# A change to a kernel

A Trainium2 kernel in Tile. Each change is traced through the code before it is run; then its result is given, and at the end why.

## The inputs

From the reference program:

~~~python
D_MODEL = 1024
BATCH = 1
SEQ = 256
DEPTH = 2
N_MIXERS = 2
GRID_W = 64
Q_BLOCK = 128
EPS = 1e-6
A_HEAD_DIM = 64
A_N_HEADS = D_MODEL // (2 * A_HEAD_DIM)
A_ROT = A_HEAD_DIM // 4
ROPE_THETA_1D = 500000.0
B_HEAD_DIM = 128
B_N_HEADS = D_MODEL // B_HEAD_DIM
B_N_KV = max(1, B_N_HEADS // 4)
B_GROUP = B_N_HEADS // B_N_KV
ROPE_THETA_AXIAL = 10000.0
D_FF = -(-8 * D_MODEL // (3 * 256)) * 256
N_A_LAYERS = (DEPTH + 1) // 2
N_B_LAYERS = DEPTH // 2
DEPTH_2 = 1
GMLP_WIDTH = 768
GMLP_GROUPS = 4
GMLP_GROUP_DIM = GMLP_WIDTH // GMLP_GROUPS
GMLP_CHUNK = 128
HEAD_DIM = 64
HEADS_PER_GROUP = 4
DILATED_GROUPS = ((128, 1), (512, 4), (2048, 16))
N_ATTN_GROUPS = 3
N_ATTN_HEADS = N_ATTN_GROUPS * HEADS_PER_GROUP
ATTN_WIDTH = N_ATTN_HEADS * HEAD_DIM
ATTN_OUT_WIDTH = HEADS_PER_GROUP * HEAD_DIM
ATTN_BLOCK = 128
ROPE_THETA = 500000.0
ROT_DIM = HEAD_DIM // 4
N_BRANCHES = 2
IN_WIDTH = 2 * GMLP_WIDTH + 3 * ATTN_WIDTH + N_BRANCHES * D_MODEL
D_FF_2 = 2816
def setup_inputs(seed=0):
    out = dict(first_inputs(seed))
    for name, value in second_inputs(seed + 1).items():
        if name != "x":
            out[name + "_2"] = value
    return out
def setup_inputs(seed=0):
    import zlib
    import numpy as np
    out = dict(_drawn_inputs(seed))
    spreads = {}
    factors = {'ada_b': 2.785,
     'norm1_g': 8.0,
     'norm2_g': 5.829,
     'a_lam_q1': 3.585,
     'a_lam_k1': 8.0,
     'a_lam_q2': 8.0,
     'a_subln_g': 8.0,
     'b_qnorm_g': 8.0,
     'b_knorm_g': 8.0,
     'mix_norm_g_2': 4.736,
     'gmlp_norm_g_2': 8.0,
     'ffn_norm_g_2': 10.926,
     'conv_b_2': 31.464,
     'final_norm_g_2': 8.064}
    for name, (base, spread) in spreads.items():
        noise = np.random.default_rng([zlib.crc32(name.encode()), seed]).standard_normal(out[name].shape)
        drawn = base * np.exp(spread * noise) if base else spread * noise
        out[name] = __import__('jax').numpy.asarray(drawn.astype(out[name].dtype))
    for name, factor in factors.items():
        out[name] = (out[name] * factor).astype(out[name].dtype)
    return out
~~~

## The kernel

This version passes the check below. Parts that the changes do not touch are left out, as marked.

~~~python
import math
from contextlib import ExitStack
import numpy as np
import concourse.bass as bass
import concourse.tile as tile
from concourse import mybir
from concourse._compat import with_exitstack
F32 = mybir.dt.float32
F32R = mybir.dt.float32r
I32 = mybir.dt.int32
AF = mybir.ActivationFunctionType
ALU = mybir.AluOpType
AX = mybir.AxisListType
PSUM = bass.MemoryType.PSUM
S = 256
UN = 1024
RB = 10
LIFT = 0
TM = 2
LAG = (2, 1, 1)
PACE0 = 1.0
RATE0 = 1.2
EXTRA = 7
HOLD = 4
SPLIT = 5
PRE = 4
D = 1024
KC = 8
FC = 22
EPS = 1e-6
EPS2 = EPS * EPS
PI_LO = float(np.nextafter(np.float32(math.pi), np.float32(0)))
NEG = -1e30
COLS = {}
# ... lines 35 to 42 left out
NCOL = _n
ROWS = {}
# ... lines 45 to 48 left out
NROW = _n
CONS = {}
# ... lines 51 to 54 left out
NCON = _n
class Stream:
    def __init__(self, tc, nc, units, whole, raw_p, hi_p, lo_p, rb, ahead):
        self.whole = whole
        self.tc, self.nc, self.units = tc, nc, units
        self.hold = []
        self.raw_p, self.hi_p, self.lo_p = raw_p, hi_p, lo_p
        self.rb, self.ahead = rb, ahead
        self.ndma = 0
        self.nconv = 0
        self.raw, self.hi, self.lo = {}, {}, {}
        self.cur = -1
    def dma(self, upto):
        while self.ndma <= min(upto, len(self.units) - 1):
            j = self.ndma
            ap = self.units[j]
            n = ap.shape[1]
            t = self.raw_p.tile([128, UN], F32, tag="raw", name="raw")
            self.last_dma = self.nc.sync.dma_start(out=t[:, :n], in_=ap)
            self.raw[j] = t
            self.ndma += 1
    def conv(self, upto, prefetch=True):
        while self.nconv <= min(upto, len(self.units) - 1):
# ... lines 78 to 85 left out
            hi = self.hi[j] = self.hi_p.tile([128, UN], F32R, tag="hi", name="hi")
            lo = self.lo[j] = self.lo_p.tile([128, UN], F32R, tag="lo", name="lo")
# ... lines 88 to 93 left out
    def behind(self):
        st = ExitStack()
        for i in self.hold:
            st.enter_context(self.tc.issue_after(i))
        return st
    def next_raw(self, ahead=None, prefetch=True):
        self.cur += 1
        self.conv(self.cur + (self.ahead if ahead is None else ahead), prefetch)
        return self.raw.pop(self.cur)
    def next(self, ahead=None):
        self.cur += 1
        self.conv(self.cur + (self.ahead if ahead is None else ahead))
        return self.hi.pop(self.cur), self.lo.pop(self.cur)
class Lane:
    def __init__(self, tc, width, lift=0):
        self.tc, self.width, self.lift = tc, width, lift
        self.pace, self.credit = 1.0, 0.0
        self.wait, self.act, self.done = [], [], set()
    def step(self, gen):
        with self.tc.high_priority(offset=min(self.lift, self.tc.cur_priority)) if self.lift else ExitStack():
            next(gen)
    def add(self, gen, deps=(), front=False):
        key = object()
        self.wait.insert(0 if front else len(self.wait), (key, gen, deps))
        return key
    def tick(self):
# ... lines 120 to 139 left out
    def busy(self):
        return bool(self.wait or self.act)
    def finish(self, keys):
        while not all(k in self.done for k in keys):
            self.tick()
@with_exitstack
def fused_blocks_kernel(ctx, tc, A, out):
    nc = tc.nc
    V, SC, T, G = nc.vector, nc.scalar, nc.tensor, nc.gpsimd
    uid = iter(range(1000))
    def pool(name, bufs=1, **kw):
        return ctx.enter_context(tc.tile_pool(name=name, bufs=bufs, **kw))
# ... lines 152 to 161 left out
    class Phase:
        def __init__(self):
            self.st = ExitStack()
            self.pools = {}
        def __enter__(self):
            return self
        def __exit__(self, *a):
            return self.st.__exit__(*a)
        def tile(self, shape, dt, tag, bufs=1):
            if tag not in self.pools:
                self.pools[tag] = self.st.enter_context(tc.tile_pool(name=f"ph_{tag}_{next(uid)}", bufs=bufs))
            return self.pools[tag].tile(shape, dt, tag=tag, name=tag)
    def mmb():
        return mm_p.tile([128, 512], F32, tag="mm", name="mm")
    def atb():
        return at_p.tile([128, 512], F32, tag="at", name="at")
    def scb():
        return sc_p.tile([128, 512], F32, tag="sc", name="sc")
    def f32(ap):
        return ap.bitcast(F32)
    units = []
    whole = set(range(2 * SPLIT))
    def add_units(name, part=None, first_whole=False):
        ap = A[name]
        if first_whole:
            whole.update((len(units), len(units) + 1))
        for i in part or range(ap.shape[0]):
            if ap.shape[2] <= UN:
                units.append(ap[i])
                continue
            o = 0
            for k in (8, 7, 7):
                units.append(ap[i, :, o:o + k * 128])
                o += k * 128
# ... lines 196 to 213 left out
    W = Stream(tc, nc, units, whole, raw_p, hi_p, lo_p, RB, 3)
    cb = cst.tile([128, D], F32, name="cb")
    nc.sync.dma_start(out=cb, in_=A["c"].broadcast_to([128, D]))
    cols = cst.tile([128, NCOL], F32, name="cols")
    SC.dma_start(out=cols, in_=A["cols"])
    x = per.tile([128, KC, S], F32, name="x")
    for i in range(0, KC, 4):
        nc.sync.dma_start(out=x[:, i:i + 4], in_=A["x"][:, i:i + 4])
    pos = cst.tile([128, 2], I32, name="pos")
    cons = cst.tile([128, NCON], F32, name="cons")
    rows = cst.tile([128, NROW], F32, name="rows")
    def late_inputs():
        nc.sync.dma_start(out=cons, in_=A["cons"])
        nc.sync.dma_start(out=rows, in_=A["rows"].broadcast_to([128, NROW]))
        nc.sync.dma_start(out=pos, in_=A["pos"])
    def col(name, i=0, n=None):
        o, w = COLS[name]
        return cols[:, o + i:o + (w if n is None else i + n)]
    def row(name):
        o, w = ROWS[name]
        return rows[:, o:o + w]
    def con(name):
        o, w = CONS[name]
        return cons[:, o:o + w]
    ident = con("ident")
    onesD = cst.tile([128, 128], F32, name="onesD")
    V.memset(onesD, 1.0 / D)
    epsc = cst.tile([128, 1], F32, name="epsc")
    V.memset(epsc, EPS)
    eps2c = cst.tile([128, 1], F32, name="eps2c")
    V.memset(eps2c, EPS2)
    epsD = cst.tile([128, 128], F32, name="epsD")
    V.memset(epsD, EPS / D)
    mod = [cst.tile([128, 48], F32, name=f"mod{i}") for i in range(2)]
    ada_raw = {}
    early = ctx.enter_context(ExitStack())
    ada_p = early.enter_context(tc.tile_pool(name="adap", bufs=6))
    def ada_dma(l, u):
        t = ada_p.tile([128, D], F32, tag="ada", name="ada")
        with tc.issue_after(W.last_dma.ins) if W.ndma else ExitStack():
            nc.sync.dma_start(out=t, in_=A[f"ada{l}"][u])
        ada_raw[l, u] = t
    def ada_dot(l, u):
        w = ada_raw.pop((l, u))
        with tc.issue_after(W.last_lo.ins) if hasattr(W, "last_lo") else ExitStack(), W.behind():
            V.tensor_tensor_reduce(
                out=w, in0=w, in1=cb, scale=1.0, scalar=0.0, op0=ALU.mult, op1=ALU.add,
                accum_out=mod[l][:, u:u + 1],
            )
    adab = [col("adab0"), col("adab1")]
    modv = [cst.tile([128, 48], F32, name=f"modv{i}") for i in range(2)]
    def pair(t, base):
        return t[:, base:base + 16].rearrange("p (k two) -> p k two", two=2)
    def mod_shift_scale(l, base, g, k0, n):
        m, b, v = pair(mod[l], base), pair(adab[l], base), pair(modv[l], base)
        ks = slice(k0, k0 + n)
        V.tensor_tensor(v[:, ks, :], m[:, ks, :], b[:, ks, :], op=ALU.add)
        V.scalar_tensor_tensor(v[:, ks, 1], v[:, ks, 1], 1.0, g[:, ks], op0=ALU.add, op1=ALU.mult)
    def mod_gate(l, base, n=8):
        V.tensor_tensor(modv[l][:, base:base + n], mod[l][:, base:base + n], adab[l][:, base:base + n], op=ALU.add)
    def scale_col(l, base, k):
        return modv[l][:, base + 2 * k + 1:base + 2 * k + 2]
    def shift_col(l, base, k):
        return modv[l][:, base + 2 * k:base + 2 * k + 1]
    def gate_col(l, base, c):
        return modv[l][:, base + c:base + c + 1]
    tab = {"load": None, "used": []}
    def table(name):
        with ExitStack() as st:
            for i in tab["used"]:
                st.enter_context(tc.issue_after(i))
            tab["load"] = SC.preload_act_table_set(name).ins
        tab["used"] = [tab["load"]]
    def lut(*a, **k):
        with tc.issue_after(tab["load"]):
            i = SC.activation(*a, **k)
        tab["used"].append(i.ins)
        return i
    LNEXP, SILU, GELU, EXPTANH = "natural_log_exp_and_others", "silu_and_others", "gelu_and_others", "exp_and_others"
    def mm3(o, sh, sl, mh, ml, start, stop):
        T.matmul(o, lhsT=sh, rhs=mh, start=start, stop=False)
        T.matmul(o, lhsT=sh, rhs=ml, start=False, stop=False)
        T.matmul(o, lhsT=sl, rhs=mh, start=False, stop=stop)
    def rsqrt_refine(y, neg_half_a, tmp, out_y):
        V.tensor_tensor(tmp, y, y, op=ALU.mult)
        V.tensor_tensor(tmp, tmp, neg_half_a, op=ALU.mult)
        return V.scalar_tensor_tensor(out_y, tmp, 1.5, y, op0=ALU.add, op1=ALU.mult)
    hh = per.tile([128, KC, S], F32R, name="hh")
    hl = per.tile([128, KC, S], F32R, name="hl")
    xs = per.tile([128, KC, S + 1], F32, name="xs")
    nst = {}
    def square_into(key, c, scale=None):
        if not nst["pe"] and c in (0, KC - 1):
            sq = nrm.tile([128, S], F32, tag="acc" + key, name="acc", bufs=2)
        else:
            sq = sq_p.tile([128, S], F32, tag="sq", name="sq")
# ... lines 310 to 324 left out
    def sum_sq(terms):
        ss = atb()[:, :S]
        ms = [(w, sq) for w, key in terms for sq in nst[key]]
        for n, (w, sq) in enumerate(ms):
            T.matmul(ss, lhsT=w, rhs=sq, start=n == 0, stop=n == len(ms) - 1)
        return ss
    def rstd_from(ss, bias=None, out_tag="rs_o"):
        y = nrm.tile([128, S], F32, tag="rs_y", name="rs_y")
        a = nrm.tile([128, S], F32, tag="rs_a", name="rs_a")
        tmp = nrm.tile([128, S], F32, tag="rs_t", name="rs_t")
        o = nrm.tile([128, S], F32, tag=out_tag, name="rs_o", bufs=2 if out_tag == "accf" else 1)
        lut(y, ss, AF.Ln, bias=bias or epsc)
        lut(y, y, AF.Exp, scale=-0.5)
        V.tensor_scalar(a, ss, -0.5, -0.5 * (EPS2 if bias is eps2c else EPS), op0=ALU.mult, op1=ALU.add)
        rsqrt_refine(y, a, tmp, o)
        return o
    def scale_chunk(c, scale, shift):
        if scale is not None:
            SC.activation(xs[:, c, :S], x[:, c, :], AF.Copy, scale=scale(c))
        if shift is not None:
            SC.copy(xs[:, c, S:], shift(c))
    def update_x(c, ps, gate, scale=None, shift=None):
        if gate is None:
            V.tensor_tensor(x[:, c, :], ps, x[:, c, :], op=ALU.add)
        else:
            V.scalar_tensor_tensor(x[:, c, :], ps, gate, x[:, c, :], op0=ALU.mult, op1=ALU.add)
        square_into("m", c)
        scale_chunk(c, scale, shift)
    def normed(r, shift):
        for c in range(KC):
            t = sq_p.tile([128, S], F32, tag="sq", name="sq")
            V.tensor_tensor(t, xs[:, c, :S], r, op=ALU.mult)
            if shift is None:
                i = SC.copy(hh[:, c, :], t)
                j = V.tensor_tensor(hl[:, c, :], t, f32(hh[:, c, :]), op=ALU.subtract)
            else:
                i = SC.activation(hh[:, c, :], t, AF.Identity, bias=shift(c))
                j = V.scalar_tensor_tensor(hl[:, c, :], t, shift(c), f32(hh[:, c, :]), op0=ALU.add, op1=ALU.subtract)
            if c == HOLD:
                W.hold = [i.ins, j.ins]
    def finish_norm(shift, first=None):
        ss = nst["ss"] if nst["pe"] else sum_sq([(onesD, "m")])
        nst["pe"] = False
        r = rstd_from(ss)
        o = first(shift) if first else None
        normed(r, shift)
        return r, o
    att = Lane(tc, 4, LIFT)
    ada = Lane(tc, 1)
    rate = [1.0, 0.0]
    def tick():
        att.tick()
        rate[1] += rate[0]
        while rate[1] >= 1.0:
            rate[1] -= 1.0
            ada.tick()
    need = {}
    def ada_job(l, us, after):
        def g():
            for i, u in enumerate(us):
                for v in us[i:i + 4]:
                    if (l, v) not in ada_raw:
                        ada_dma(l, v)
                ada_dot(l, u)
                yield
            after()
        return g()
    def evac_rope(ph, bank, cc, ss_):
        tm = ph.tile([128, 2, 4, 64], F32, "tm", TM)
        b = bank.rearrange("p (t n e) -> p t n e", t=2, n=4)
        SC.copy(tm[:, :, :, 16:], b[:, :, :, 16:])
        ra = ph.tile([128, 2, 4, 16], F32, "ra")
        rb = ph.tile([128, 2, 4, 16], F32, "rb")
        cb_ = cc.unsqueeze(2).to_broadcast([128, 2, 4, 16])
        s1 = ss_[:, :, 0:8].unsqueeze(2).to_broadcast([128, 2, 4, 8])
        s2 = ss_[:, :, 8:16].unsqueeze(2).to_broadcast([128, 2, 4, 8])
        V.tensor_tensor(ra, b[:, :, :, 0:16], cb_, op=ALU.mult)
        V.tensor_tensor(rb[:, :, :, 0:8], b[:, :, :, 8:16], s1, op=ALU.mult)
        V.tensor_tensor(rb[:, :, :, 8:16], b[:, :, :, 0:8], s2, op=ALU.mult)
        V.tensor_tensor(
            tm[:, :, :, 0:16].rearrange("p t n e -> p (t n) e"),
            ra.rearrange("p t n e -> p (t n) e"), rb.rearrange("p t n e -> p (t n) e"), op=ALU.add,
        )
        return tm.rearrange("p t n e -> p t (n e)")
    def split_bank(bank, n, hi, lo):
        SC.copy(hi, bank[:, :n])
        V.tensor_tensor(lo, bank[:, :n], f32(hi), op=ALU.subtract)
    def trans2f(ph, tm, tag, bufs=2):
        bk = atb()
        for j in range(2):
            for t in range(2):
                T.transpose(bk[:, j * 256 + t * 128:j * 256 + t * 128 + 128], tm[:, t, j * 128:(j + 1) * 128], ident)
        o = ph.tile([128, 2, 256], F32, tag, bufs)
        SC.copy(o.rearrange("p j q -> p (j q)"), bk)
        return o
    def trans_wf(ph, p):
        bk = atb()
        for kt in range(2):
            for qt in range(2):
                T.transpose(bk[:, kt * 256 + qt * 128:kt * 256 + qt * 128 + 128], p[:, qt, kt * 128:kt * 128 + 128], ident)
        o = ph.tile([128, 2, 256], F32, "wT", 2)
        SC.copy(o.rearrange("p j q -> p (j q)"), bk)
        return o
    ropea_c = con("ropea")[:, 0:32].rearrange("p (t e) -> p t e", t=2)
    ropea_s = con("ropea")[:, 32:64].rearrange("p (t e) -> p t e", t=2)
    def proj_tok(bank):
        for u in range(2):
            wh, wl = W.next()
            w_h = wh.rearrange("p (k n) -> p k n", k=4)
            w_l = wl.rearrange("p (k n) -> p k n", k=4)
            for t in range(2):
                ts_ = slice(t * 128, t * 128 + 128)
                for k in range(4):
                    kk = 4 * u + k
                    mm3(bank[:, t * 256:t * 256 + 256], hh[:, kk, ts_], hl[:, kk, ts_], w_h[:, k], w_l[:, k],
                        kk == 0 and t == 0, kk == KC - 1 and t == 1)
            tick()
    def proj_feat(o, wh, wl, k0, kn, mh, ml, first, last):
        for k in range(kn):
            ks = slice(k * 128, k * 128 + 128)
            mm3(o, wh[:, ks], wl[:, ks], mh[:, k0 + k], ml[:, k0 + k], first and k == 0, last and k == kn - 1)
    def out_proj(oh, ol, hk, preps, l, gbase):
        acc = None
        held = []
        for h in range(8):
            if acc is None:
                att.finish(preps)
                acc = [mmb() for _ in range(4)]
            att.finish([hk[h]])
            wh, wl = W.next(ahead=3 if h < 6 else 8 - h)
            if h < 6:
                for c in range(KC):
                    cs = slice(c * 128, c * 128 + 128)
                    mm3(acc[c // 2][:, (c % 2) * 256:(c % 2) * 256 + 256], wh[:, cs], wl[:, cs], oh[:, h], ol[:, h], h == 0 and c % 2 == 0, False)
                tick()
            else:
                held.append((wh, wl))
        ada.finish([need[f"g1{l}"], need[f"s2{l}"]])
        rate[0] = 0.0
        nst["pe"] = True
        for b in range(4):
            for c in (2 * b, 2 * b + 1):
                cs = slice(c * 128, c * 128 + 128)
                for j in range(2):
                    wh, wl = held[j]
                    mm3(acc[b][:, (c % 2) * 256:(c % 2) * 256 + 256], wh[:, cs], wl[:, cs], oh[:, 6 + j], ol[:, 6 + j], False, j == 1 and c % 2 == 1)
            for c in (2 * b, 2 * b + 1):
                update_x(c, acc[b][:, (c % 2) * 256:(c % 2) * 256 + 256], gate_col(l, gbase, c),
                         lambda c: scale_col(l, 24, c), lambda c: shift_col(l, 24, c))
    def ffn_in_first(shift):
        n = S if shift is None else S + 1
        bs = mmb(), mmb()
        for u in range(2):
            w = W.next_raw().rearrange("p (k s n) -> p k s n", k=4, s=2)
            for k in range(4):
                kk = 4 * u + k
                for s in range(2):
                    T.matmul(bs[s][:, :n], lhsT=w[:, k, s], rhs=xs[:, kk, :n], start=kk == 0, stop=kk == KC - 1)
        return bs
# ... lines 484 to 511 left out
    def swiglu(shift, upd, needs):
        r, bs = finish_norm(shift, ffn_in_first)
        table(SILU)
        with Phase() as ph:
            ffh = ph.tile([128, FC, S], F32R, "ffh")
            ffl = ph.tile([128, FC, S], F32R, "ffl")
            for f in range(FC):
                sg = ph.tile([128, S], F32, "sg", 2)
                pr = ph.tile([128, S], F32, "pr", 2)
                if f == 0:
                    sh = ph.tile([128, 2], F32, "sh")
                    for b, o, z in zip(bs, (sg, pr), (sh[:, 0:1], sh[:, 1:2])):
                        SC.copy(z, b[:, S:S + 1])
                        V.tensor_tensor(o, b[:, :S], r, op=ALU.mult)
                    lut(sg, sg, AF.Silu, bias=sh[:, 0:1])
                    V.scalar_tensor_tensor(pr, pr, sh[:, 1:2], sg, op0=ALU.add, op1=ALU.mult)
                else:
                    b = ffn_in()
                    lut(sg, b[:, :S], AF.Silu)
                    V.tensor_tensor(pr, b[:, S:], sg, op=ALU.mult)
                SC.copy(ffh[:, f], pr)
                V.tensor_tensor(ffl[:, f], pr, f32(ffh[:, f]), op=ALU.subtract)
                tick()
            ada.finish([need[n] for n in needs])
            table(LNEXP)
            ffn_out(ffh, ffl, upd)
    cc2 = cst.tile([128, 2, 16], F32, name="cc2")
    ss2 = cst.tile([128, 2, 16], F32, name="ss2")
    def rope_tables():
        rp = cst.tile([128, 2, 16], F32, name="rp")
        rn = cst.tile([128, 2, 16], F32, name="rn")
        rh = cst.tile([128, 2, 16], F32R, name="rh")
        rl = cst.tile([128, 2, 16], F32, name="rl")
        rm = cst.tile([128, 2, 16], F32, name="rm")
        posf = cst.tile([128, 2], F32, name="posf")
# ... lines 547 to 573 left out
        V.tensor_tensor(rm, rm, rp, op=ALU.max)
# ... lines 575 to 581 left out
    def start_dma(k):
        if k < KC:
            ada_dma(0, 2 * k)
            ada_dma(0, 2 * k + 1)
            W.dma(2 * k + 1)
            if 1 <= k <= EXTRA:
                ada_dma(0, 15 + k)
# ... lines 589 to 593 left out
    def layer0():
        ph = Phase()
        banks = [b() for b in (atb, mmb, mmb, scb) * 2]
        for k in range(KC):
# ... lines 598 to 607 left out
            V.scalar_tensor_tensor(h, x[:, k, :], sc, r0, op0=ALU.mult, op1=ALU.mult)
            SC.activation(hh[:, k, :], h, AF.Identity, bias=sh)
            V.tensor_scalar(h, h, sh, None, op0=ALU.add)
            V.tensor_tensor(hl[:, k, :], h, f32(hh[:, k, :]), op=ALU.subtract)
            for g in range(2):
                split = k >= SPLIT
                w = W.next(ahead=0) if split else W.next_raw(0, False)
                for t in range(2):
                    ts_ = slice(t * 128, t * 128 + 128)
                    for j in range(4):
                        o = banks[4 * g + j][:, t * 256:t * 256 + 256]
                        js = slice(j * 256, j * 256 + 256)
                        a, z = k == 0 and t == 0, k == KC - 1 and t == 1
                        if split:
                            mm3(o, hh[:, k, ts_], hl[:, k, ts_], w[0][:, js], w[1][:, js], a, z)
                        else:
                            T.matmul(o, lhsT=xs[:, k, ts_], rhs=w[:, js], start=a, stop=z)
        for u in range(16, 16 + RB):
# ... lines 626 to 628 left out
        lamt = cst.tile([128, 8], F32, name="lamt")
        lj = cst.tile([128, 64], F32, name="lj")
        lrow = row("lam").rearrange("p (f e) -> p f e", f=4)
        for i in range(2):
            V.tensor_tensor_reduce(
                out=lj, in0=lrow[:, 2 * i], in1=lrow[:, 2 * i + 1], scale=1.0, scalar=0.0,
                op0=ALU.mult, op1=ALU.add, accum_out=lamt[:, i:i + 1],
            )
        LAM0 = 0.8 - 0.6 * math.exp(0.0)
        gsub = cst.tile([128, 1], F32, name="gsub")
        V.tensor_scalar(gsub, col("subg"), 1.0 - LAM0, None, op0=ALU.mult)
        lut(lamt[:, 2:4], lamt[:, 0:2], AF.Exp)
        V.tensor_tensor(lamt[:, 4:5], lamt[:, 3:4], lamt[:, 2:3], op=ALU.subtract)
        V.tensor_scalar(lamt[:, 5:6], lamt[:, 4:5], -LAM0, None, op0=ALU.add)
        neglam = lamt[:, 5:6]
        oh = ph.tile([128, 8, S], F32R, "oh")
        ol = ph.tile([128, 8, S], F32R, "ol")
        grp = {}
        vts = {}
        def prep_a(g, q, k):
            qt = evac_rope(ph, q, ropea_c, ropea_s)
            kt = evac_rope(ph, k, ropea_c, ropea_s)
            yield
            grp[g] = trans2f(ph, qt, "qT", 4), trans2f(ph, kt, "kT", 4)
        def prep_v(g, v):
            vts[g] = xs[:, 2 * g:2 * g + 2, :S]
            SC.copy(vts[g], v.rearrange("p (t e) -> p t e", t=2))
        def head_a(h):
            g, j = divmod(h, 2)
            qT, kT = grp[g]
            bks = [scb(), scb()]
            for qt in range(2):
                qs = slice(qt * 128, qt * 128 + 128)
                for c in range(2):
                    rs_ = slice(64 * c, 64 * c + 64)
                    T.matmul(bks[c][:, qt * 256:qt * 256 + 256], lhsT=qT[rs_, j, qs], rhs=kT[rs_, j], start=qt == 0, stop=qt == 1)
            st = ph.tile([128, 24], F32, "st", 4)
            p = ph.tile([128, 4, 256], F32, "p", 3)
            for c in range(2):
                V.tensor_reduce(st[:, 2 * c:2 * c + 2], bks[c].rearrange("p (q k) -> p q k", q=2), axis=AX.X, op=ALU.max)
            V.tensor_scalar(st[:, 4:8], st[:, 0:4], -0.125, None, op0=ALU.mult)
            for c in range(2):
                for qt in range(2):
                    i = 2 * c + qt
                    lut(p[:, i], bks[c][:, qt * 256:qt * 256 + 256], AF.Exp, bias=st[:, 4 + i:5 + i], scale=0.125,
                        accum_out=st[:, 8 + i:9 + i])
            V.reciprocal(st[:, 12:14], st[:, 10:12])
            V.scalar_tensor_tensor(st[:, 12:14], st[:, 12:14], neglam, st[:, 8:10], op0=ALU.mult, op1=ALU.mult)
            for qt in range(2):
                V.scalar_tensor_tensor(p[:, qt], p[:, 2 + qt], st[:, 12 + qt:13 + qt], p[:, qt], op0=ALU.mult, op1=ALU.add)
            V.scalar_tensor_tensor(st[:, 14:16], st[:, 8:10], EPS, st[:, 8:10], op0=ALU.mult, op1=ALU.mult)
            for _ in range(LAG[0]):
                yield
            wT = trans_wf(ph, p)
            for _ in range(LAG[1]):
                yield
            while g not in vts:
                yield
            vt = vts[g]
            av = atb()[:, :256].rearrange("p (t e) -> p t e", t=2)
            for qt in range(2):
                for kt in range(2):
                    T.matmul(av[:, qt], lhsT=wT[:, kt, qt * 128:qt * 128 + 128], rhs=vt[:, kt, j * 128:j * 128 + 128],
                             start=qt == 0 and kt == 0, stop=qt == 1 and kt == 1)
            ao = ph.tile([128, 2, 128], F32, "ao", 2)
            for qt in range(2):
                SC.activation(ao[:, qt], av[:, qt], AF.Square, accum_out=st[:, 16 + qt:17 + qt])
            V.scalar_tensor_tensor(st[:, 16:18], st[:, 16:18], 1.0 / 128, st[:, 14:16], op0=ALU.mult, op1=ALU.add)
            lut(st[:, 18:20], st[:, 16:18], AF.Ln)
            lut(st[:, 18:20], st[:, 18:20], AF.Exp, scale=-0.5)
            V.tensor_scalar(st[:, 16:18], st[:, 16:18], -0.5, None, op0=ALU.mult)
            rsqrt_refine(st[:, 18:20], st[:, 16:18], st[:, 20:22], st[:, 22:24])
            for qt in range(2):
                SC.activation(ao[:, qt], av[:, qt], AF.Copy, scale=st[:, 22 + qt:23 + qt])
            for _ in range(LAG[2]):
                yield
            bk = atb()[:, :S]
            for qt in range(2):
                T.transpose(bk[:, qt * 128:qt * 128 + 128], ao[:, qt], ident)
            SC.activation(oh[:, h, :], bk, AF.Copy, scale=gsub)
            V.scalar_tensor_tensor(ol[:, h, :], bk, gsub, f32(oh[:, h, :]), op0=ALU.mult, op1=ALU.subtract)
        gk = {}
        hk = {}
# ... lines 712 to 719 left out
        att.tick()
        need["g10"] = ada.add(ada_job(0, list(range(16 + EXTRA, 24)), lambda: mod_gate(0, 16)))
        need["s20"] = ada.add(ada_job(0, list(range(24, 40)), lambda: mod_shift_scale(0, 24, col("n2g0"), 0, 8)))
        rate[0] = RATE0
        for g in range(4):
# ... lines 725 to 727 left out
        with ph:
            out_proj(oh, ol, hk, [], 0, 16)
        att.pace = 1.0
    layer0()
    need["g20"] = ada.add(ada_job(0, list(range(40, 48)), lambda: mod_gate(0, 40)))
    need["s11"] = ada.add(ada_job(1, list(range(0, 16)), lambda: mod_shift_scale(1, 0, col("n1g1"), 0, 8)))
    need["g11"] = ada.add(ada_job(1, list(range(16, 24)), lambda: mod_gate(1, 16)))
    need["s21"] = ada.add(ada_job(1, list(range(24, 40)), lambda: mod_shift_scale(1, 24, col("n2g1"), 0, 8)))
    need["g21"] = ada.add(ada_job(1, list(range(40, 48)), lambda: mod_gate(1, 40)))
    rate[0] = 0.72
    swiglu(lambda c: shift_col(0, 24, c), lambda c, b: update_x(c, b, gate_col(0, 40, c), lambda c: scale_col(1, 0, c)),
           ("g20", "s11"))
    finish_norm(lambda c: shift_col(1, 0, c))
    rb_c = con("ropeb")[:, 0:256].rearrange("p (t r e) -> p t r e", t=2, r=2)
    rb_s = con("ropeb")[:, 256:512].rearrange("p (t r e) -> p t r e", t=2, r=2)
    def layer1(ph):
        def norm_rope(bank, g):
            b = bank.rearrange("p (t n e) -> p t n e", t=2, n=2)
            tm = ph.tile([128, 2, 2, 128], F32, "tm", 2)
            st = ph.tile([128, 16], F32, "st2", 3)
            sqj = ph.tile([128, 128], F32, "sqj")
            for t in range(2):
                for n in range(2):
                    i = 2 * t + n
                    SC.activation(sqj, b[:, t, n], AF.Square, accum_out=st[:, i:i + 1])
            V.tensor_scalar(st[:, 4:8], st[:, 0:4], 1.0 / 128, EPS, op0=ALU.mult, op1=ALU.add)
            lut(st[:, 8:12], st[:, 4:8], AF.Ln)
            lut(st[:, 8:12], st[:, 8:12], AF.Exp, scale=-0.5)
            V.tensor_scalar(st[:, 4:8], st[:, 4:8], -0.5, None, op0=ALU.mult)
            rsqrt_refine(st[:, 8:12], st[:, 4:8], st[:, 12:16], st[:, 0:4])
            for t in range(2):
                for n in range(2):
                    i = 2 * t + n
                    V.scalar_tensor_tensor(tm[:, t, n], b[:, t, n], st[:, i:i + 1], g, op0=ALU.mult, op1=ALU.mult)
            ra = ph.tile([128, 2, 2, 64], F32, "ra")
            rb = ph.tile([128, 2, 2, 64], F32, "rb")
            for t in range(2):
                v = tm[:, t].rearrange("p n (r e) -> p n r e", r=2)
                cc = rb_c[:, t].unsqueeze(1).to_broadcast([128, 2, 2, 64])
                s1 = rb_s[:, t, :, 0:32].unsqueeze(1).to_broadcast([128, 2, 2, 32])
                s2 = rb_s[:, t, :, 32:64].unsqueeze(1).to_broadcast([128, 2, 2, 32])
                V.tensor_tensor(ra, v, cc, op=ALU.mult)
                V.tensor_tensor(rb[:, :, :, 0:32], v[:, :, :, 32:64], s1, op=ALU.mult)
                V.tensor_tensor(rb[:, :, :, 32:64], v[:, :, :, 0:32], s2, op=ALU.mult)
                V.tensor_tensor(v, ra, rb, op=ALU.add)
            return tm.rearrange("p t n e -> p t (n e)")
        kv = {}
        grp = {}
        def prep_k(bank):
            kt = norm_rope(bank, row("kng"))
            yield
            kv["k"] = trans2f(ph, kt, "k1", 1)
        def prep_v(bank):
            kv["v"] = ph.tile([128, 2, 256], F32, "v1")
            SC.copy(kv["v"].rearrange("p t e -> p (t e)"), bank)
            yield
        def prep_q(g, bank):
            qt = norm_rope(bank, row("qng"))
            yield
            grp[g] = trans2f(ph, qt, "qT", 4)
        BS = 128 ** -0.5
        oh1 = ph.tile([128, 8, S], F32R, "oh")
        ol1 = ph.tile([128, 8, S], F32R, "ol")
        def head_b(h):
            g, j = divmod(h, 2)
            qT, kT, vt = grp[g], kv["k"], kv["v"]
            n = h // 4
            bk = scb()
            p = ph.tile([128, 2, 256], F32, "p", 3)
            st = ph.tile([128, 8], F32, "st", 4)
            for qt in range(2):
                T.matmul(bk[:, qt * 256:qt * 256 + 256], lhsT=qT[:, j, qt * 128:qt * 128 + 128], rhs=kT[:, n],
                         start=qt == 0, stop=qt == 1)
            V.tensor_reduce(st[:, 0:2], bk.rearrange("p (c k) -> p c k", c=2), axis=AX.X, op=ALU.max)
            V.tensor_scalar(st[:, 2:4], st[:, 0:2], -BS, None, op0=ALU.mult)
            for qt in range(2):
                lut(
                    p[:, qt], bk[:, qt * 256:qt * 256 + 256], AF.Exp, bias=st[:, 2 + qt:3 + qt], scale=BS,
                    accum_out=st[:, 4 + qt:5 + qt],
                )
            V.reciprocal(st[:, 6:8], st[:, 4:6])
            for qt in range(2):
                V.tensor_scalar(p[:, qt], p[:, qt], st[:, 6 + qt:7 + qt], None, op0=ALU.mult)
            yield
            wT = trans_wf(ph, p)
            yield
            av = atb()[:, :S]
            for kt in range(2):
                T.matmul(av, lhsT=vt[:, kt, n * 128:n * 128 + 128], rhs=wT[:, kt], start=kt == 0, stop=kt == 1)
            SC.copy(oh1[:, h, :], av)
            V.tensor_tensor(ol1[:, h, :], av, f32(oh1[:, h, :]), op=ALU.subtract)
        hk = {}
        qk_ = []
# ... lines 821 to 826 left out
        for g in range(4):
            b = mmb()
            proj_tok(b)
            q = att.add(prep_q(g, b), front=True)
            qk_.append(q)
            for j in range(2):
                hk[2 * g + j] = att.add(head_b(2 * g + j), (q, *kk))
        out_proj(oh1, ol1, hk, qk_, 1, 16)
    with Phase() as ph1:
        layer1(ph1)
    ada.add(rope_tables())
    rate[0] = 0.72
    gfm = cst.tile([128, 8], F32, name="gfm")
    V.tensor_tensor(gfm, col("fing"), col("mixg"), op=ALU.mult)
    def upd_final(c, b):
        xc = x[:, c, :]
        V.scalar_tensor_tensor(xc, b, gate_col(1, 40, c), xc, op0=ALU.mult, op1=ALU.add)
        square_into("m", c)
        square_into("f", c, scale=col("fing", c, 1))
        scale_chunk(c, lambda c: gfm[:, c:c + 1], None)
    swiglu(lambda c: shift_col(1, 24, c), upd_final, ("g21",))
    while ada.busy():
        ada.tick()
    early.close()
    mix = [(onesD, "f"), (epsD, "m")]
    r12 = rstd_from(sum_sq(mix), eps2c)
    rcol = cst.tile([128, 2], F32, name="rcol")
    mcol = atb()[:, 0:2]
    ms = [(w, sq, t) for w, key in mix for sq in nst[key] for t in range(2)]
    for n, (w, sq, t) in enumerate(ms):
        T.matmul(mcol[:, t:t + 1], lhsT=sq[:, t * 128:t * 128 + 128], rhs=w[:, 0:1], start=n == 0, stop=n == len(ms) - 1)
    rct = cst.tile([128, 6], F32, name="rct")
    lut(rct[:, 0:2], mcol, AF.Ln, bias=eps2c)
    lut(rct[:, 0:2], rct[:, 0:2], AF.Exp, scale=-0.5)
    V.tensor_scalar(rct[:, 2:4], mcol, -0.5, -0.5 * EPS2, op0=ALU.mult, op1=ALU.add)
    rsqrt_refine(rct[:, 0:2], rct[:, 2:4], rct[:, 4:6], rcol)
# ... lines 863 to 875 left out
    yah = ph2.tile([128, 6, S], F32R, "yah")
    yal = ph2.tile([128, 6, S], F32R, "yal")
    v2h = ph2.tile([128, 2, 768], F32R, "v2h")
    v2l = ph2.tile([128, 2, 768], F32R, "v2l")
    ybh = ph2.tile([128, 2, S], F32R, "ybh")
    ybl = ph2.tile([128, 2, S], F32R, "ybl")
    with Phase() as ph:
        wsm = ph.tile([128, 4, 128], F32, "wsm")
        wsh = ph.tile([128, 4, 128], F32R, "wsh")
        wsl = ph.tile([128, 4, 128], F32R, "wsl")
        gmg = ph.tile([128, 768], F32, "gmg")
        G.dma_start(out=wsm, in_=A["wsp"])
        G.dma_start(out=gmg, in_=A["gmg"].broadcast_to([128, 768]))
# ... lines 889 to 892 left out
        V.tensor_tensor(wsl, wsm, f32(wsh), op=ALU.subtract)
        vz = ph.tile([128, 2, 768], F32, "vz")
        uz = ph.tile([128, 2, 768], F32, "uz")
        vnh = ph.tile([128, 2, 768], F32R, "vnh")
        vnl = ph.tile([128, 2, 768], F32R, "vnl")
# ... lines 898 to 907 left out
        def spatial():
            st = ph.tile([128, 16], F32, "st2")
            sj = ph.tile([128, 768], F32, "sj")
# ... lines 911 to 943 left out
        for i in range(3):
            b = mmb()
            proj_tok(b)
            bs3 = b.rearrange("p (t n) -> p t n", t=2)
            vs = slice(i * 256, i * 256 + 256)
            SC.copy(v2h[:, :, vs], bs3)
            V.tensor_tensor(v2l[:, :, vs], bs3, f32(v2h[:, :, vs]), op=ALU.subtract)
        att.finish([sp])
    def attention2(ph):
        qk2 = {}
        masks = ph.tile([128, 1152], F32, "masks")
        G.dma_start(out=masks, in_=A["masks"])
        mask0, mask1 = masks[:, 0:384], masks[:, 384:1152]
        def prep_c(p, g, bank):
            tm = evac_rope(ph, bank, cc2, ss2)
            yield
            bk = atb()
            for j in range(2):
                for t in range(2):
                    T.transpose(bk[:, j * 256 + t * 128:j * 256 + t * 128 + 128], tm[:, t, j * 128:(j + 1) * 128], ident)
            hi = ph.tile([128, 512], F32R, f"c{g}h")
            lo = ph.tile([128, 512], F32R, f"c{g}l")
            split_bank(bk, 512, hi, lo)
            qk2[p, g] = hi.rearrange("p (j q) -> p j q", j=2), lo.rearrange("p (j q) -> p j q", j=2)
        def slot_c(s):
            p, j = divmod(s, 2)
            rs_ = slice(64 * j, 64 * j + 64)
            st = ph.tile([128, 16], F32, "st2", 2)
            e0 = ph.tile([128, 384], F32, "e0")
            e1 = ph.tile([128, 768], F32, "e1")
            b0 = scb()
            for g in range(3):
                hi, lo = qk2[p, g]
                mm3(b0[:, g * 128:g * 128 + 256], hi[rs_, 0, 0:128], lo[rs_, 0, 0:128], hi[rs_, 1], lo[rs_, 1], True, True)
            V.tensor_tensor_reduce(out=e0, in0=b0[:, :384], in1=mask0, scale=1.0, scalar=-3e38, op0=ALU.add, op1=ALU.max,
                                   accum_out=st[:, 0:1])
            b1 = scb()
            b2 = scb()
            for g in range(3):
                hi, lo = qk2[p, g]
                o = b1[:, g * 256:g * 256 + 256] if g < 2 else b2[:, :256]
                mm3(o, hi[rs_, 0, 128:256], lo[rs_, 0, 128:256], hi[rs_, 1], lo[rs_, 1], True, True)
            V.tensor_tensor_reduce(out=e1[:, :512], in0=b1, in1=mask1[:, :512], scale=1.0, scalar=-3e38, op0=ALU.add,
                                   op1=ALU.max, accum_out=st[:, 1:2])
            V.tensor_tensor_reduce(out=e1[:, 512:], in0=b2[:, :256], in1=mask1[:, 512:], scale=1.0, scalar=-3e38,
                                   op0=ALU.add, op1=ALU.max, accum_out=st[:, 2:3])
            V.tensor_tensor(st[:, 1:2], st[:, 1:2], st[:, 2:3], op=ALU.max)
            V.tensor_scalar(st[:, 2:4], st[:, 0:2], -0.125, None, op0=ALU.mult)
            lut(e0, e0, AF.Exp, bias=st[:, 2:3], scale=0.125, accum_out=st[:, 4:5])
            lut(e1, e1, AF.Exp, bias=st[:, 3:4], scale=0.125, accum_out=st[:, 5:6])
            V.reciprocal(st[:, 6:8], st[:, 4:6])
            V.tensor_scalar(e0, e0, st[:, 6:7], None, op0=ALU.mult)
            V.tensor_scalar(e1, e1, st[:, 7:8], None, op0=ALU.mult)
            yield
            for g in range(3):
                hi = ph.tile([128, 2, S], F32R, "wzh", 2)
                lo = ph.tile([128, 2, S], F32R, "wzl", 2)
                G.memset(f32(hi[:, 1, 0:128]), 0.0)
                G.memset(f32(lo[:, 1, 0:128]), 0.0)
                bk = atb()
                T.transpose(bk[:, 0:128], e0[:, g * 128:g * 128 + 128], ident)
                T.transpose(bk[:, 128:256], e1[:, g * 256:g * 256 + 128], ident)
                T.transpose(bk[:, 256:384], e1[:, g * 256 + 128:g * 256 + 256], ident)
                if g == 2:
                    att.done.add(("slot", s))
                SC.copy(hi[:, 0, :], bk[:, 0:256])
                SC.copy(hi[:, 1, 128:], bk[:, 256:384])
                V.tensor_tensor(lo[:, 0, :], bk[:, 0:256], f32(hi[:, 0, :]), op=ALU.subtract)
                V.tensor_tensor(lo[:, 1, 128:], bk[:, 256:384], f32(hi[:, 1, 128:]), op=ALU.subtract)
                yield
                if g == 0:
                    av = atb()[:64, :S]
                hd = g * 4 + s
                vs = slice(hd * 64, hd * 64 + 64)
                for kt in range(2):
                    a, z = g == 0 and kt == 0, g == 2 and kt == 1
                    T.matmul(av, lhsT=v2h[:, kt, vs], rhs=hi[:, kt], start=a, stop=False)
                    T.matmul(av, lhsT=v2h[:, kt, vs], rhs=lo[:, kt], start=False, stop=False)
                    T.matmul(av, lhsT=v2l[:, kt, vs], rhs=hi[:, kt], start=False, stop=z)
            SC.copy(ybh[rs_, p, :], av)
            V.tensor_tensor(ybl[rs_, p, :], av, f32(ybh[rs_, p, :]), op=ALU.subtract)
        att.done.add(("slot", -1))
        gts = ph.tile([128, 16, S], F32, "gts")
        prev = ()
        for p in range(2):
            kk = []
            for g in range(3):
                b = mmb()
                proj_tok(b)
                kk.append(att.add(prep_c(p, g, b), prev, front=True))
            prev = tuple(att.add(slot_c(s), (*kk, ("slot", s - 1))) for s in (2 * p, 2 * p + 1))
            for u in range(4 * p, 4 * p + 4):
                b = mmb()
                for s in range(2):
                    wh, wl = W.next()
                    proj_feat(b[:, s * 256:s * 256 + 256], wh, wl, 0, 8, hh, hl, True, True)
                    tick()
                lut(gts[:, 2 * u:2 * u + 2].rearrange("p a b -> p (a b)"), b, AF.Tanh, scale=0.5)
        while att.busy():
            att.tick()
        for c in range(KC):
            wh, wl = W.next()
            b = mmb()
            proj_feat(b[:, :256], wh, wl, 0, 6, yah, yal, True, True)
            proj_feat(b[:, 256:], wh[:, 768:], wl[:, 768:], 0, 2, ybh, ybl, True, True)
            mab = ph.tile([128, 2, S], F32, "tm", 2)
            ma, mb = mab[:, 0], mab[:, 1]
            V.scalar_tensor_tensor(ma, gts[:, c], 1.0, b[:, :256], op0=ALU.add, op1=ALU.mult)
            V.scalar_tensor_tensor(mb, gts[:, 8 + c], 1.0, b[:, 256:], op0=ALU.add, op1=ALU.mult)
            V.tensor_tensor(ma, ma, mb, op=ALU.add)
            SC.activation(hh[:, c], ma, AF.Copy, scale=0.5)
            V.scalar_tensor_tensor(hl[:, c], ma, 0.5, f32(hh[:, c]), op0=ALU.mult, op1=ALU.subtract)
            tick()
    with ph2:
# ... lines 1058 to 1060 left out
    for c in range(KC):
        wh, wl = W.next()
        b = atb()[:, :S]
        proj_feat(b, wh, wl, 0, 8, hh, hl, True, True)
        update_x(c, b, None, lambda c: col("ffng", c, 1))
        tick()
    rf, bf = finish_norm(None, ffn_in_first)
    with Phase() as ph:
        ffh = ph.tile([128, FC, S], F32R, "ffh")
        ffl = ph.tile([128, FC, S], F32R, "ffl")
        table(GELU)
        for f in range(FC):
            cv = ph.tile([128, S], F32, "sg", 2)
            pr = ph.tile([128, S], F32, "pr", 2)
            if f == 0:
                b = ph.tile([128, 2 * S], F32, "bf")
# ... lines 1077 to 1101 left out
    ada = f(i["ada_w"])
# ... lines 1103 to 1137 left out
    def kcols(w, starts):
        v = w.reshape(2, 4, 128, -1)
        u = np.stack([v[:, :, :, s:s + 256].transpose(0, 2, 1, 3) for s in starts])
        return f(u.reshape(2 * len(starts), 128, 1024))
# ... lines 1142 to 1147 left out
    def gate_up(w):
        v = w.reshape(2, 4, 128, 2, FC, 128)
        return f(v.transpose(4, 0, 2, 1, 3, 5).reshape(2 * FC, 128, 1024))
    def chunks(w):
        k = w.shape[0] // 128
        return f(w.reshape(k, 128, 8, 128).transpose(2, 1, 0, 3).reshape(8, 128, k * 128))
# ... lines 1154 to 1161 left out
    qk = np.stack([wq, wk], axis=3).transpose(0, 2, 1, 3, 4).reshape(D, 1536)
# ... lines 1163 to 1172 left out
def _masks():
    q, k = np.arange(S)[:, None], np.arange(S)[None, :]
    dist = q - k
    m = []
    for window, dil in ((128, 1), (512, 4), (2048, 16)):
        ok = (dist >= 0) & (dist % dil == 0) & (dist // dil <= window // dil)
        m.append(np.where(ok, 0.0, NEG))
    m0 = np.concatenate([a[:128, :128] for a in m], axis=1)
    m1 = np.concatenate([a[128:] for a in m], axis=1)
    return np.ascontiguousarray(np.concatenate([m0, m1], axis=1).astype(np.float32))
def _consts():
    c = {}
    c["ident"] = np.eye(128, dtype=np.float32)
    t = np.arange(S, dtype=np.float32)
    def angles(pos, half, theta):
        fr = np.float32(theta) ** (-np.arange(half, dtype=np.float32) / np.float32(half))
        a = (pos[:, None] * fr[None, :].astype(np.float32)).astype(np.float32).astype(np.float64)
        co, si = np.cos(a), np.sin(a)
        return np.concatenate([co, co], 1), np.concatenate([-si, si], 1)
# ... lines 1192 to 1201 left out
def kernel(**inputs):
# ... lines 1203 to 1207 left out
    aps = {
        n: nc.dram_tensor(f"in_{n}", a.shape, mybir.dt.from_np(a.dtype), kind="ExternalInput").ap()
        for n, a in arrays.items()
    }
    o = nc.dram_tensor("out_0", (128, KC, S), F32, kind="ExternalOutput").ap()
# ... lines 1213 to 1218 left out
~~~

## The check

Each version is built for the chip and then run in the instruction-level simulator with its race detector on. The run must end, and the outputs must be finite and agree with the reference within bounds. A version can fail by a data race, a semaphore race, a deadlock, NaN or inf, wrong values, a read of memory that it has not written, or a refusal by the build. The simulator fills memory that was never written with NaN and refuses most reads of bytes that still belong to an earlier tile. Tile gives a tile its slot at its first write; tiles of one tag take their slots in the order in which the code first writes them, while other ready work may be reordered; a deadlock over slots is found when the kernel is built.

## Change 1, to the kernel above

~~~diff
--- before.py
+++ after.py
@@ -409,13 +409,16 @@
     def split_bank(bank, n, hi, lo):
         SC.copy(hi, bank[:, :n])
         V.tensor_tensor(lo, bank[:, :n], f32(hi), op=ALU.subtract)
-    def trans2f(ph, tm, tag, bufs=2):
+    def trans2f(ph, tm, tag, bufs=2, scale=None):
         bk = atb()
         for j in range(2):
             for t in range(2):
                 T.transpose(bk[:, j * 256 + t * 128:j * 256 + t * 128 + 128], tm[:, t, j * 128:(j + 1) * 128], ident)
         o = ph.tile([128, 2, 256], F32, tag, bufs)
-        SC.copy(o.rearrange("p j q -> p (j q)"), bk)
+        if scale is None:
+            SC.copy(o.rearrange("p j q -> p (j q)"), bk)
+        else:
+            SC.activation(o.rearrange("p j q -> p (j q)"), bk, AF.Copy, scale=scale)
         return o
     def trans_wf(ph, p):
         bk = atb()
@@ -649,7 +652,7 @@
             qt = evac_rope(ph, q, ropea_c, ropea_s)
             kt = evac_rope(ph, k, ropea_c, ropea_s)
             yield
-            grp[g] = trans2f(ph, qt, "qT", 4), trans2f(ph, kt, "kT", 4)
+            grp[g] = trans2f(ph, qt, "qT", 4, 0.125), trans2f(ph, kt, "kT", 4)
         def prep_v(g, v):
             vts[g] = xs[:, 2 * g:2 * g + 2, :S]
             SC.copy(vts[g], v.rearrange("p (t e) -> p t e", t=2))
@@ -665,12 +668,12 @@
             st = ph.tile([128, 24], F32, "st", 4)
             p = ph.tile([128, 4, 256], F32, "p", 3)
             for c in range(2):
-                V.tensor_reduce(st[:, 2 * c:2 * c + 2], bks[c].rearrange("p (q k) -> p q k", q=2), axis=AX.X, op=ALU.max)
-            V.tensor_scalar(st[:, 4:8], st[:, 0:4], -0.125, None, op0=ALU.mult)
+                V.tensor_reduce(st[:, 2 * c:2 * c + 2], bks[c].rearrange("p (q k) -> p q k", q=2), axis=AX.X, op=ALU.max,
+                                negate=True)
             for c in range(2):
                 for qt in range(2):
                     i = 2 * c + qt
-                    lut(p[:, i], bks[c][:, qt * 256:qt * 256 + 256], AF.Exp, bias=st[:, 4 + i:5 + i], scale=0.125,
+                    lut(p[:, i], bks[c][:, qt * 256:qt * 256 + 256], AF.Exp, bias=st[:, i:i + 1],
                         accum_out=st[:, 8 + i:9 + i])
             V.reciprocal(st[:, 12:14], st[:, 10:12])
             V.scalar_tensor_tensor(st[:, 12:14], st[:, 12:14], neglam, st[:, 8:10], op0=ALU.mult, op1=ALU.mult)
@@ -734,14 +737,29 @@
     need["g11"] = ada.add(ada_job(1, list(range(16, 24)), lambda: mod_gate(1, 16)))
     need["s21"] = ada.add(ada_job(1, list(range(24, 40)), lambda: mod_shift_scale(1, 24, col("n2g1"), 0, 8)))
     need["g21"] = ada.add(ada_job(1, list(range(40, 48)), lambda: mod_gate(1, 40)))
+    ropeb = {"k": con("ropeb"), "q": early.enter_context(tc.tile_pool(name="ropeq", bufs=1)).tile([128, 512], F32, name="ropeq")}
+    def gain_tables():
+        for n in "qk":
+            g = row(n + "ng").rearrange("p (r e) -> p r e", r=2)
+            for t in range(2):
+                for half, o in enumerate((0, 256)):
+                    src = con("ropeb")[:, o + t * 128:o + t * 128 + 128].rearrange("p (r e) -> p r e", r=2)
+                    dst = ropeb[n][:, o + t * 128:o + t * 128 + 128].rearrange("p (r e) -> p r e", r=2)
+                    if half == 0:
+                        V.tensor_tensor(dst, src, g, op=ALU.mult)
+                    else:
+                        V.tensor_tensor(dst[:, :, 0:32], src[:, :, 0:32], g[:, :, 32:64], op=ALU.mult)
+                        V.tensor_tensor(dst[:, :, 32:64], src[:, :, 32:64], g[:, :, 0:32], op=ALU.mult)
+                yield
+    ada.add(gain_tables(), front=True)
     rate[0] = 0.72
     swiglu(lambda c: shift_col(0, 24, c), lambda c, b: update_x(c, b, gate_col(0, 40, c), lambda c: scale_col(1, 0, c)),
            ("g20", "s11"))
     finish_norm(lambda c: shift_col(1, 0, c))
-    rb_c = con("ropeb")[:, 0:256].rearrange("p (t r e) -> p t r e", t=2, r=2)
-    rb_s = con("ropeb")[:, 256:512].rearrange("p (t r e) -> p t r e", t=2, r=2)
     def layer1(ph):
-        def norm_rope(bank, g):
+        def norm_rope(bank, n):
+            rb_c = ropeb[n][:, 0:256].rearrange("p (t r e) -> p t r e", t=2, r=2)
+            rb_s = ropeb[n][:, 256:512].rearrange("p (t r e) -> p t r e", t=2, r=2)
             b = bank.rearrange("p (t n e) -> p t n e", t=2, n=2)
             tm = ph.tile([128, 2, 2, 128], F32, "tm", 2)
             st = ph.tile([128, 16], F32, "st2", 3)
@@ -758,7 +776,7 @@
             for t in range(2):
                 for n in range(2):
                     i = 2 * t + n
-                    V.scalar_tensor_tensor(tm[:, t, n], b[:, t, n], st[:, i:i + 1], g, op0=ALU.mult, op1=ALU.mult)
+                    SC.activation(tm[:, t, n], b[:, t, n], AF.Copy, scale=st[:, i:i + 1])
             ra = ph.tile([128, 2, 2, 64], F32, "ra")
             rb = ph.tile([128, 2, 2, 64], F32, "rb")
             for t in range(2):
@@ -774,7 +792,7 @@
         kv = {}
         grp = {}
         def prep_k(bank):
-            kt = norm_rope(bank, row("kng"))
+            kt = norm_rope(bank, "k")
             yield
             kv["k"] = trans2f(ph, kt, "k1", 1)
         def prep_v(bank):
@@ -782,7 +800,7 @@
             SC.copy(kv["v"].rearrange("p t e -> p (t e)"), bank)
             yield
         def prep_q(g, bank):
-            qt = norm_rope(bank, row("qng"))
+            qt = norm_rope(bank, "q")
             yield
             grp[g] = trans2f(ph, qt, "qT", 4)
         BS = 128 ** -0.5
@@ -807,7 +825,7 @@
                 )
             V.reciprocal(st[:, 6:8], st[:, 4:6])
             for qt in range(2):
-                V.tensor_scalar(p[:, qt], p[:, qt], st[:, 6 + qt:7 + qt], None, op0=ALU.mult)
+                SC.activation(p[:, qt], p[:, qt], AF.Copy, scale=st[:, 6 + qt:7 + qt])
             yield
             wT = trans_wf(ph, p)
             yield
@@ -996,30 +1014,23 @@
             V.tensor_scalar(e1, e1, st[:, 7:8], None, op0=ALU.mult)
             yield
             for g in range(3):
-                hi = ph.tile([128, 2, S], F32R, "wzh", 2)
-                lo = ph.tile([128, 2, S], F32R, "wzl", 2)
-                G.memset(f32(hi[:, 1, 0:128]), 0.0)
-                G.memset(f32(lo[:, 1, 0:128]), 0.0)
+                hi = ph.tile([128, 384], F32R, "wzh", 2)
+                lo = ph.tile([128, 384], F32R, "wzl", 2)
                 bk = atb()
                 T.transpose(bk[:, 0:128], e0[:, g * 128:g * 128 + 128], ident)
                 T.transpose(bk[:, 128:256], e1[:, g * 256:g * 256 + 128], ident)
                 T.transpose(bk[:, 256:384], e1[:, g * 256 + 128:g * 256 + 256], ident)
                 if g == 2:
                     att.done.add(("slot", s))
-                SC.copy(hi[:, 0, :], bk[:, 0:256])
-                SC.copy(hi[:, 1, 128:], bk[:, 256:384])
-                V.tensor_tensor(lo[:, 0, :], bk[:, 0:256], f32(hi[:, 0, :]), op=ALU.subtract)
-                V.tensor_tensor(lo[:, 1, 128:], bk[:, 256:384], f32(hi[:, 1, 128:]), op=ALU.subtract)
+                split_bank(bk, 384, hi, lo)
                 yield
                 if g == 0:
                     av = atb()[:64, :S]
                 hd = g * 4 + s
                 vs = slice(hd * 64, hd * 64 + 64)
                 for kt in range(2):
-                    a, z = g == 0 and kt == 0, g == 2 and kt == 1
-                    T.matmul(av, lhsT=v2h[:, kt, vs], rhs=hi[:, kt], start=a, stop=False)
-                    T.matmul(av, lhsT=v2h[:, kt, vs], rhs=lo[:, kt], start=False, stop=False)
-                    T.matmul(av, lhsT=v2l[:, kt, vs], rhs=hi[:, kt], start=False, stop=z)
+                    o, ws = (av, slice(0, 256)) if kt == 0 else (av[:, 128:], slice(256, 384))
+                    mm3(o, v2h[:, kt, vs], v2l[:, kt, vs], hi[:, ws], lo[:, ws], g == 0 and kt == 0, g == 2 and kt == 1)
             SC.copy(ybh[rs_, p, :], av)
             V.tensor_tensor(ybl[rs_, p, :], av, f32(ybh[rs_, p, :]), op=ALU.subtract)
         att.done.add(("slot", -1))
~~~

### Trace

1. Hunks.
- `trans2f`: optional `scale`; the evacuation of `bk` (tag "at") becomes an activation Copy.
- `prep_a`: "qT" is scaled by 0.125.
- `head_a`: the max is negated into `st[:, 0:4]`; Exp takes its bias from there and loses `scale`.
- New pool "ropeq" [128, 512] F32 on `early`; `gain_tables` on lane `ada` writes it and overwrites `con("ropeb")`.
- `norm_rope`: takes a name, reads `ropeb[n]`; `tm` is written by ScalarE without `g`.
- `prep_k`, `prep_q`: pass "k", "q".
- `head_b`: `p` is normalised on ScalarE.
- `slot_c`: "wzh", "wzl" shrink to [128, 384]; memsets go; `split_bank` and `mm3` into `av` (tag "at").

2. Scale in `head_a`. Before: exp(0.125·s − 0.125·max). After: `qT` holds 0.125·q, so `bks` holds s' = 0.125·s. A power of two scales fp32 without rounding. With `negate=True` the reduce leaves −max(s') in `st[:, 2c:2c+2]`. Is the bias column right? For c=0, qt=0, i=0; for c=1, qt=0, i=2; for c=1, qt=1, i=3. The reduce of `bks[c]` over "p q k" puts query half qt in column 2c+qt = i. Columns 4:8 are now unwritten. The remaining reads of `st` are 8:10, 10:12, 12:14, 14:16 and 16:24, so none touches them. The Trainium skill does not say whether `tensor_reduce` takes `negate`; this remains an open risk of a build refusal. If it negated the input, the bias would be −min and Exp could overflow. The second call `trans2f(ph, kt, "kT", 4)` passes no scale, so the factor is applied once.

3. Table state. The new `SC.activation(..., AF.Copy, ...)` calls bypass `lut`. Can one run under a set that lacks the function? The Trainium skill, "ScalarE: Activation LUTs", states that copy is present in every set. The operands are a PSUM or SBUF source, an fp32 SBUF destination, and an immediate or [128,1] scale, all forms an ACTIVATE takes.

4. `gain_tables`, by hand. `for n in "qk"` runs q first; `row("qng")` is 128 wide, giving g[r=2, e=64].
- Step 1 (q, t=0): ropeq[0:128] = cos·g; ropeq[256:384] in 32-wide halves.
- Step 2 (q, t=1): ropeq[128:256] and [384:512]. All 512 columns are now written.
- Steps 3 and 4 (k): the same ranges of `con("ropeb")`, with dst equal to src.

Could q read a table already multiplied by `kng`? One generator traces all q reads before the k writes, and Tile's write-after-read edge on `cons` holds that order. The in-place ops overlap exactly, element on element, and each column is multiplied once. All operands are SBUF from partition 0 on VectorE. `cons` and `rows` come from `late_inputs`, already consumed in `layer0` (`ident`, `row("lam")`).

5. Gain algebra. Old: v = b·rstd·g, out[0:32] = v[0:32]·cos + v[32:64]·s1, out[32:64] = v[32:64]·cos + v[0:32]·s2, per r. New: v = b·rstd. The cos table carries g at its own index. `rb[..., 0:32] = v[..., 32:64]·s1` needs g[32:64], and `dst[:, :, 0:32] = src[:, :, 0:32]·g[:, :, 32:64]` supplies it. The other half takes g[0:32], as `rb[..., 32:64]` needs. The layout "(t r e)" puts t at stride 128, matching `o + t * 128`. The products differ by rounding only.

6. Shadowed name. `norm_rope(bank, n)` reuses `n` in `for n in range(2)`. Is `ropeb[n]` read after the shadowing? `rb_c` and `rb_s` are formed on the first two lines, ahead of both loops, so the lookup sees "q" or "k".

7. Are the tables traced before `norm_rope` reads them? `ada.add(..., front=True)` puts the job first in `wait`. `out_proj` ended with `ada.finish` on "g10" and "s20", the only earlier printed jobs, so nothing is active; `rate[1]` is below 1. In `swiglu`, the 22 calls to `tick()` in the printed loop alone, at 0.72, give 15 or 16 lane ticks. The generator needs 4 steps plus one to end. The body of `Lane.tick` is left out. On the printed lines, a lane of width 1 reaches "g20" and "s11" only behind the front job, and `ada.finish` on both precedes `layer1`. The extra ticks delay the ada jobs. Each is still forced: "g20" and "s11" by `needs`, "g11" and "s21" in `out_proj`, "g21" in the second `swiglu`. `mod_gate` and `mod_shift_scale` therefore remain ahead of their readers.

8. Pool "ropeq". It opens on `early` after `layer0()`, whose `with ph:` has closed, so it sits above "adap". The later `Phase` pools open and close above it, and `early.close()` releases ropeq, then adap. The nesting is intact, and its last reader is in `layer1`. Growth is 512·4 = 2048 bytes per partition through both `swiglu` calls and `layer1`. The base pools are in lines left out, so the total cannot be formed. The pool is gone before `ph2` and `attention2`, where "wzh" and "wzl" shrink from 2×2048 to 2×1536 bytes each.

9. ScalarE neighbours in `norm_rope` and `head_b`. The copy into `tm[:, t, n]` reads `st[:, i]`, i = 0..3, which `rsqrt_refine(..., st[:, 0:4])` wrote on VectorE; Tile draws that edge. The bank is now read by ScalarE only, so no second engine reads it. "tm" has 2 slots. Its release needs the rope ops on VectorE and the transposes on TensorE, and those need an "at" bank that ScalarE evacuates. Could the third `tm` write block that evacuation? The first write of `tm` stands at the same trace point as before, and Tile places it only when a slot is free in its schedule, with the evacuation ahead of it. In `head_b`, the chain is Exp, `V.reciprocal`, then Copy in place, with no new tile and no cycle.

10. `slot_c`. The transposes fill `bk[:, 0:384]` in three blocks: keys 0:128 × queries 0:128, keys 0:128 × queries 128:256, and keys 128:256 × queries 128:256. `split_bank(bk, 384, hi, lo)` writes all 384 columns of both tiles. For kt=0, rhs `[0:256]` goes into `av` [64, 256]. For kt=1, rhs `[256:384]` goes into `av[:, 128:]`, 128 wide on both sides. The dropped part was `hi[:, 1, 0:128]`, which was all zeros.

Accumulation: at g=0, kt=0 the first matmul has `start=True` and writes columns 0:256 on partitions 0:63. The Trainium skill, "PSUM — Partial Sum Buffer", states that a matmul without that flag adds where the bit is set. At g=0, kt=1, g=1 and g=2, every matmul lands inside those columns with `start=False` and adds. The transposes of g=1 and g=2 use other live "at" tiles, hence other banks. The final matmul, the one with `stop`, covers columns 128:256 only; the same page gives that flag no effect on hardware. `mm3(o, v2h, v2l, hi, lo)` yields hi·hi, hi·lo, lo·hi, the same three terms as before. The removed memsets take with them only GpSimd waits on bytes that no longer exist.

11. Weighing. No printed line gives a fault that is certain. The open risks, in the order they would be met, are a refusal of `negate`, 2 KiB more SBUF, and a slot cycle from the shifted ada ticks, all at build. The riskiest new access is the read of `ropeb[n]` in `norm_rope` after the in-place overwrite. It is closed by the q-before-k order of `for n in "qk"` and by `ada.finish([need[n] for n in needs])` behind the front job. The version is expected to pass.

Verdict before the run: it passes the check (chance of passing: 77 in 100).

### Result

The version passed the check.

## Why change 1 passed

A near version read memory that it had not written, or went out of bounds:

~~~text
RuntimeError: Attempt to read data for sbuf tensor ropeq_1740 (id: 241) accessed memory that's potentially conflicting with
  - oh_601 (line 173, id: 105)
~~~

From that version to this one:

~~~diff
--- before.py
+++ after.py
@@ -752,5 +752,5 @@
                         V.tensor_tensor(dst[:, :, 32:64], src[:, :, 32:64], g[:, :, 0:32], op=ALU.mult)
                 yield
-    ada.add(gain_tables())
+    ada.add(gain_tables(), front=True)
     rate[0] = 0.72
     swiglu(lambda c: shift_col(0, 24, c), lambda c, b: update_x(c, b, gate_col(0, 40, c), lambda c: scale_col(1, 0, c)),
@@ -1015,8 +1015,6 @@
             yield
             for g in range(3):
-                hi = ph.tile([128, 2, S], F32R, "wzh", 2)
-                lo = ph.tile([128, 2, S], F32R, "wzl", 2)
-                G.memset(f32(hi[:, 1, 0:128]), 0.0)
-                G.memset(f32(lo[:, 1, 0:128]), 0.0)
+                hi = ph.tile([128, 384], F32R, "wzh", 2)
+                lo = ph.tile([128, 384], F32R, "wzl", 2)
                 bk = atb()
                 T.transpose(bk[:, 0:128], e0[:, g * 128:g * 128 + 128], ident)
@@ -1025,8 +1023,5 @@
                 if g == 2:
                     att.done.add(("slot", s))
-                SC.copy(hi[:, 0, :], bk[:, 0:256])
-                SC.copy(hi[:, 1, 128:], bk[:, 256:384])
-                V.tensor_tensor(lo[:, 0, :], bk[:, 0:256], f32(hi[:, 0, :]), op=ALU.subtract)
-                V.tensor_tensor(lo[:, 1, 128:], bk[:, 256:384], f32(hi[:, 1, 128:]), op=ALU.subtract)
+                split_bank(bk, 384, hi, lo)
                 yield
                 if g == 0:
@@ -1035,8 +1030,6 @@
                 vs = slice(hd * 64, hd * 64 + 64)
                 for kt in range(2):
-                    a, z = g == 0 and kt == 0, g == 2 and kt == 1
-                    T.matmul(av, lhsT=v2h[:, kt, vs], rhs=hi[:, kt], start=a, stop=False)
-                    T.matmul(av, lhsT=v2h[:, kt, vs], rhs=lo[:, kt], start=False, stop=False)
-                    T.matmul(av, lhsT=v2l[:, kt, vs], rhs=hi[:, kt], start=False, stop=z)
+                    o, ws = (av, slice(0, 256)) if kt == 0 else (av[:, 128:], slice(256, 384))
+                    mm3(o, v2h[:, kt, vs], v2l[:, kt, vs], hi[:, ws], lo[:, ws], g == 0 and kt == 0, g == 2 and kt == 1)
             SC.copy(ybh[rs_, p, :], av)
             V.tensor_tensor(ybl[rs_, p, :], av, f32(ybh[rs_, p, :]), op=ALU.subtract)
~~~

The weakest point was trace order: `gain_tables` must be stepped before `norm_rope` reads `ropeb[n]`. By the language's rule, dependencies follow the order in which the code issues accesses, so a read issued before its write waits on nothing.

`ada.add(gain_tables(), front=True)` puts the job ahead of "g20" and "s11". On a lane of width 1, `ada.finish([need[n] for n in needs])` in the first `swiglu` cannot return before its four steps are issued, and `layer1` comes later.

The near version had `ada.add(gain_tables())`, which queues the job behind "g20", "s11", "g11", "s21" and "g21". No `ada.finish` names it: `swiglu` forces the first two, and `out_proj` forces "g11" and "s21" after the `prep_q` calls. It also sets `rate[0] = 0.0`. Plain ticks would first have to pass the 32 steps of "g11", "s21" and "g21", and the run shows that they did not: `norm_rope(bank, "q")` read `ropeq` before its write. The `slot_c` lines of the diff do not touch `ropeq`. The message matches: `ropeq_1740` is read while its bytes belong to `oh_601`, likely the `oh` of the closed `layer0` phase. The refusal is the simulator's rule. On a chip the queries would be rotated by stale bytes, and the keys would lack `kng` (not run).

The q-before-k order of `for n in "qk"` keeps the query table free of `kng`.

The trace in hindsight. The forecast was right. Step 7 decided it: the front job on a lane of width 1 precedes "g20" and "s11", which `ada.finish` forces before `layer1`. The near version confirms this. Step 10 wrote partitions 0:63 beside columns 0:256, where `av = atb()[:64, :S]` covers 0:64. The pass settles the open doubts of step 11: `negate` is accepted and its bias keeps Exp finite (a softmax does not change under a shift, so the pass alone does not show which side is negated), the 2048 extra bytes fit, and no slot cycle arises. Step 7 rested on the left-out body of `Lane.tick`, and on no job being added in the left-out lines of `layer0`. Step 8 could not form the space total. Step 9's slot argument was a guess about scheduling. Steps 4 and 5 took the 128-wide `row("qng")` and the 512-wide `con("ropeb")` from their uses, since the tables are left out.

To carry over. When a change moves the writes of a new tile into a generator queued on a lane, find the `finish` call or queue position that forces those writes to be issued before the first reader. On a lane of width 1, a job without `deps` that no `finish` names is forced by a `finish` on a job queued behind it, or by a drain such as `while ada.busy()`; otherwise it rests on enough plain ticks coming before the reader.
